# A change to a kernel

A Trainium2 kernel in raw Bass. Each change is traced through the code before it is run; then its result is given, and at the end why.

## The inputs

From the reference program:

~~~python
D_MODEL = 1024
BATCH = 1
SEQ = 256
DEPTH = 2
A_WIDTH = D_MODEL // 2
A_HEAD_DIM = 128
A_HEADS = A_WIDTH // A_HEAD_DIM
A_CHUNK = 64
B_WIDTH = D_MODEL - A_WIDTH
B_HEAD_DIM = 64
B_HEADS = B_WIDTH // B_HEAD_DIM
B_CONFIGS = ((128, 1), (512, 4), (2048, 16))
EVEN_IN = 5 * A_WIDTH + 3 * B_WIDTH
C_HEADS = 8
C_HEAD_DIM = D_MODEL // C_HEADS // 2
C_Q_BLOCK = 128
ODD_IN = 3 * D_MODEL
D_FF = 2816
N_EXPERTS = 8
TOP_K = 2
ROPE_THETA = 10000.0
LN_EPS = 1e-5
RMS_EPS = 1e-5
MASK_VALUE = -1e30
MIN_FORGET = 1e-30
DEEPNORM_ALPHA = (2 * DEPTH) ** 0.25
DEEPNORM_BETA = (8 * DEPTH) ** -0.25
N_EVEN = (DEPTH + 1) // 2
N_ODD = DEPTH // 2
F32 = jnp.float32
kernel_name = 'hybrid_hgrn2_dilated_diffattn_moe_encoder'
_drawn_inputs = setup_inputs
def setup_inputs(seed: int = 0) -> dict:
    key = jax.random.key(seed)
    keys = iter(jax.random.split(key, 32))
    D = D_MODEL
    beta = DEEPNORM_BETA
    def normal(shape, scale):
        return jax.random.normal(next(keys), shape, F32) * scale
    def gain(shape):
        return 1.0 + normal(shape, 0.02)
    even_cols = jnp.concatenate([jnp.ones((3 * A_WIDTH,), F32), jnp.full((A_WIDTH,), beta, F32),
                                 jnp.ones((A_WIDTH + 2 * B_WIDTH,), F32), jnp.full((B_WIDTH,), beta, F32)])
    odd_cols = jnp.concatenate([jnp.ones((2 * D,), F32), jnp.full((D,), beta, F32)])
    return {
        'x': normal((BATCH, SEQ, D), 1.0),
        'ev_w_in': normal((N_EVEN, D, EVEN_IN), D ** -0.5) * even_cols,
        'ev_lb_logits': normal((N_EVEN, A_WIDTH), 0.5),
        'ev_hgrn_norm': gain((N_EVEN, A_HEAD_DIM)),
        'ev_w_out': normal((N_EVEN, D, D), beta * D ** -0.5),
        'ev_ln1_g': gain((N_EVEN, D)),
        'ev_ln1_b': normal((N_EVEN, D), 0.02),
        'ev_w1': normal((N_EVEN, D, D_FF), beta * D ** -0.5),
        'ev_w3': normal((N_EVEN, D, D_FF), beta * D ** -0.5),
        'ev_w2': normal((N_EVEN, D_FF, D), beta * D_FF ** -0.5),
        'ev_ln2_g': gain((N_EVEN, D)),
        'ev_ln2_b': normal((N_EVEN, D), 0.02),
        'od_w_in': normal((N_ODD, D, ODD_IN), D ** -0.5) * odd_cols,
        'od_lambda': normal((N_ODD, 4, C_HEAD_DIM), 0.1),
        'od_subln': gain((N_ODD, 2 * C_HEAD_DIM)),
        'od_w_out': normal((N_ODD, D, D), beta * D ** -0.5),
        'od_ln1_g': gain((N_ODD, D)),
        'od_ln1_b': normal((N_ODD, D), 0.02),
        'od_router': normal((N_ODD, D, N_EXPERTS), D ** -0.5),
        'od_w1': normal((N_ODD, N_EXPERTS, D, D_FF), beta * D ** -0.5),
        'od_w3': normal((N_ODD, N_EXPERTS, D, D_FF), beta * D ** -0.5),
        'od_w2': normal((N_ODD, N_EXPERTS, D_FF, D), beta * D_FF ** -0.5),
        'od_ln2_g': gain((N_ODD, D)),
        'od_ln2_b': normal((N_ODD, D), 0.02),
    }
def setup_inputs(seed=0):
    import zlib
    import numpy as np
    out = dict(_drawn_inputs(seed))
    spreads = {}
    factors = {'ev_hgrn_norm': 8.0,
     'ev_ln2_g': 2.701,
     'od_lambda': 8.0,
     'od_subln': 37.427,
     'od_ln1_g': 7.564,
     'od_ln1_b': 16.445,
     'od_ln2_g': 22.649,
     'od_ln2_b': 23.264,
     'ev_ln2_b': 2.831}
    for name, (base, spread) in spreads.items():
        noise = np.random.default_rng([zlib.crc32(name.encode()), seed]).standard_normal(out[name].shape)
        drawn = base * np.exp(spread * noise) if base else spread * noise
        out[name] = __import__('jax').numpy.asarray(drawn.astype(out[name].dtype))
    for name, factor in factors.items():
        out[name] = (out[name] * factor).astype(out[name].dtype)
    return out
~~~

## The kernel

This version passes the check below. Parts that the changes do not touch are left out, as marked.

~~~python
import math
from contextlib import ExitStack
import numpy as np
import concourse.bass as bass
from concourse import mybir
ALU = mybir.AluOpType
ACT = mybir.ActivationFunctionType
AX_X = mybir.AxisListType.X
F32 = mybir.dt.float32
F32R = mybir.dt.float32r
U8 = mybir.dt.uint8
I32 = mybir.dt.int32
P = 128
S, D = 256, 1024
NT = S // P
KD = D // P
AH, AD = 4, 128
BH, BD = 8, 64
CH, CD = 8, 64
FF = 2816
KF = FF // P
NE = 8
# ... lines 23 to 32 left out
NB = 512
# ... lines 34 to 40 left out
G_DN = [[(3, NB)] * 4, [(3, NB), (3, NB), (2, NB), (2, NB)]]
# ... lines 42 to 73 left out
    before = np.broadcast_to((e[None, :] < e[:, None]).astype(np.float32).reshape(1, -1), (P, NE * NE))
# ... lines 75 to 81 left out
def trunk(nc, a, c, out):
    with ExitStack() as ctx:
        sem = lambda name: ctx.enter_context(nc.semaphore(name))
# ... lines 85 to 87 left out
        def at(name, shape, dt=F32, offset=None):
            size = int(np.prod(shape[1:])) * (1 if dt == U8 else 4)
            here = cur[0] if offset is None else offset
            if offset is None:
                cur[0] = here + (size + 31) // 32 * 32
            assert here + size <= top, (name, here + size, top)
            return nc.alloc_sbuf_tensor_at(name, shape, dt, offset=here), here + (size + 31) // 32 * 32
# ... lines 95 to 100 left out
        xT_at = cur[0]
# ... lines 102 to 104 left out
        ident, earlier, slots = small[:, 0, :], small[:, 1, :], small[:, 2, :]
# ... lines 106 to 111 left out
        before = own("before", [P, NE, NE])
# ... lines 113 to 119 left out
        ropeT, _ = at("ropeT", [P, 2, 512], F32, o)
# ... lines 121 to 130 left out
        qkT, q1 = at("qkT", [P, 8, S], F32, oB)
        zP = [at(f"zP{i}", [P, NT, S], F32, q1 + 2048 * i)[0] for i in range(2)]
        pT = [at(f"pT{i}", [P, NT, S], F32, q1 + 4096 + 2048 * i)[0] for i in range(2)]
# ... lines 134 to 136 left out
        hT_hi, f2 = at("hT_hi", [P, KF, S], F32R, f1)
        hT_lo, f3 = at("hT_lo", [P, KF, S], F32R, f2)
        silu, f4 = at("silu", [P, NT, NU], F32, f3)
        proj2, d1 = at("proj2", [P, NT, ODD_IN], F32, after_gains)
        qkT2, d2 = at("qkT2", [P, 16, S], F32, d1)
        eP = [at(f"eP{i}", [P, 2, NT, S], F32, d2 + 4096 * i)[0] for i in range(2)]
        aP = [at(f"aP{i}", [P, NT, S], F32, d2 + 8192 + 2048 * i)[0] for i in range(2)]
        aT = [at(f"aT{i}", [P, NT, S], F32, d2 + 12288 + 2048 * i)[0] for i in range(2)]
# ... lines 145 to 147 left out
        sq2 = proj2[:, :, D:D + 512].rearrange("p t (h c) -> p t h c", h=4)
        on2 = proj2[:, :, D + 512:2 * D].rearrange("p t (h c) -> p t h c", h=4)
        four_heads = lambda v: v[:].rearrange("p a b c -> p (a b c)").rearrange("p (t h c) -> p t h c", t=NT, h=4)
        sq0, on0 = four_heads(expE[0]), four_heads(qk2[0])
        xn, m2 = at("xn", [P, NT, D], F32, after_gains)
        xe_hi, m3 = at("xe_hi", [P, KD, P], F32R, m2)
        xe_lo, m4 = at("xe_lo", [P, KD, P], F32R, m3)
        h_e, m5 = at("h_e", [P, FF], F32, m4)
        hTe_hi, m6 = at("hTe_hi", [P, KF, P], F32R, m5)
# ... lines 157 to 164 stand in the diff
        route, m16 = at("route", [P, 12, NT, NE], F32, m13)
        cmp, m17 = at("cmp", [P, 2, NT, NE, NE], F32, m16)
# ... lines 167 to 176 stand in the diff
        hi_done, lo_done, tile_used = sem("hi_done"), sem("lo_done"), sem("tile_used")
        const_in, x_in, band_in, lb_in = sem("const_in"), sem("x_in"), sem("band_in"), sem("lb_in")
        lev_in, vec_in, gain_in, rope_in = (sem(n) for n in ("lev_in", "vec_in", "gain_in", "rope_in"))
        dve_link, pool_link = sem("dve_link"), sem("pool_link")
        t_ps, t_hi, t_lo = sem("t_ps"), sem("t_hi"), sem("t_lo")
        in_act, in_dve = sem("in_act"), sem("in_dve")
        ln_mv, ln_rstd = sem("ln_mv"), sem("ln_rstd")
        ln_gain, ln_done0, ln_done1, mix_done = sem("ln_gain"), sem("ln_done0"), sem("ln_done1"), sem("mix_done")
        up_silu, up_h = sem("up_silu"), sem("up_h")
        ht_ps, ht_hi, ht_lo = sem("ht_ps"), sem("ht_hi"), sem("ht_lo")
        g_sig, g_k, g_f, g_ln, g_hi, g_lo, g_lev = (sem(n) for n in ("g_sig", "g_k", "g_f", "g_ln", "g_hi", "g_lo", "g_lev"))
        gate_c = sem("gate_c")
        lb_e, lb_d = sem("lb_e"), sem("lb_d")
        rope_done = sem("rope_done")
        bt_ps, bt_act, bt_dve = sem("bt_ps"), sem("bt_act"), sem("bt_dve")
        b_s, b_nm, b_p, b_tp, b_te, b_av = (sem(n) for n in ("b_s", "b_nm", "b_p", "b_tp", "b_te", "b_av"))
        ht2_ps, ht2_act, ht2_dve = sem("ht2_ps"), sem("ht2_act"), sem("ht2_dve")
        e_ps, e_exp, e_qk, s_ps, s_ev, o_ps = (sem(n) for n in ("e_ps", "e_exp", "e_qk", "s_ps", "s_ev", "o_ps"))
        r_sq, r_ms, r_rs = (sem(n) for n in ("r_sq", "r_ms", "r_rs"))
        rope2_pool = sem("rope2_pool")
        lam_x = sem("lam_x")
# ... lines 198 to 205 stand in the diff
        ones_set, sub_in, lm_in, lam_s = sem("ones_set"), sem("sub_in"), sem("lm_in"), sem("lam_s")
        rows_done, out_sent = sem("rows_done"), sem("out_sent")
        def by_bank(xT, b):
            return xT[:, 4 * (b % 2):4 * (b % 2) + 4, (b // 2) * P:(b // 2 + 1) * P]
        def rawv(par, j, kc, n):
            return raw[GT * par + j][:, 0:kc * n].rearrange("p (k n) -> p k n", n=n)
        def load_group(sp, q, par, shapes, srcs, first=False):
            for j, ((kc, n), src) in enumerate(zip(shapes, srcs)):
                if not first:
                    sp.wait_ge(lo_done, 2 * GT * q + GT * (par - 2) + j + 1)
                sp.dma_start(rawv(par, j, kc, n), src).then_inc(raw_full[GT * par + j], 16)
        def split_hi(act, q, par, shapes, js=range(GT), first=False, in_late=False, after_late=False):
            for j in js:
# ... lines 219 to 223 left out
                if not first:
                    act.wait_ge(tile_used, 2 * GT * q + GT * (par - 1) + j + 1)
                src = late[j] if in_late else raw[GT * par + j]
                nc.scalar.copy(whi[j][:, 0:kc * n], src[:, 0:kc * n]).then_inc(hi_done, 1)
        def split_lo(dve, q, par, shapes, js=range(GT), in_late=False):
            for j in js:
# ... lines 230 to 232 left out
                nc.vector.tensor_tensor(wlo[j][:, 0:kc * n], src[:, 0:kc * n],
                                        whi[j][:, 0:kc * n].bitcast(F32), ALU.subtract).then_inc(lo_done, 1)
# ... lines 235 to 237 left out
        def tile_products(pe, q, par, j, kc, n, k0, lhs, outs, first_k, last_k):
            pe.wait_ge(lo_done, 2 * GT * q + GT * par + j + 1)
            hi, lo = lhs
            for kk in range(kc):
# ... lines 242 to 244 left out
                for ps, t0 in outs:
                    nc.tensor.matmul(ps, hi[:, k, t0:t0 + P], w_h, start=(k == first_k), stop=False)
                    nc.tensor.matmul(ps, hi[:, k, t0:t0 + P], w_l, start=False, stop=False)
                    last = nc.tensor.matmul(ps, lo[:, k, t0:t0 + P], w_h, start=False, stop=(k == last_k))
            last.then_inc(tile_used, 1)
# ... lines 250 to 272 left out
        TURNS = [(0, 4, 6, 3), (4, 4, 7, 4), (8, 4, 6, 5), (12, 4, 7, 6), (16, 3, 6, 7), (19, 3, 3, None)]
        TURN_AFTER = {after: g for g, (_, _, _, after) in enumerate(TURNS) if after is not None}
        GATHER_AFTER = 2
# ... lines 276 to 292 left out
        def _(sp):
# ... lines 294 to 344 left out
        def _(pool):
            n_link = [0]
            def link(ins):
                n_link[0] += 1
                ins.then_inc(pool_link, 1)
                pool.wait_ge(pool_link, n_link[0])
# ... lines 351 to 359 left out
            def add_bias(i):
                pool.wait_ge(ln_gain, i + 1)
                nc.gpsimd.tensor_tensor(x[:, 0, :], x[:, 0, :], gains[:, 1, :], ALU.add).then_inc(ln_done0, 1)
# ... lines 363 to 370 left out
            def rotate(src, t, tmp, done):
# ... lines 372 to 382 left out
                nc.gpsimd.tensor_tensor(half[:, :, 0, :], Ah[:, :, 0, :], Bh[:, :, 1, :], ALU.subtract).then_inc(done, 1)
                nc.gpsimd.tensor_tensor(half[:, :, 1, :], Ah[:, :, 1, :], Bh[:, :, 0, :], ALU.add).then_inc(done, 1)
# ... lines 385 to 395 left out
            for t in range(NT):
                link(nc.gpsimd.tensor_tensor(proj[:, t, GA:GA + 512], proj[:, t, GA:GA + 512],
                                             sga[:, t, :], ALU.mult))
                v = proj[:, t, GA:GA + 512].rearrange("p (h c) -> p h c", h=AH)
                nc.gpsimd.tensor_tensor(v, v, hnorm[:, None, :].broadcast_to([P, AH, AD]), ALU.mult).then_inc(gate_c, 1)
# ... lines 401 to 404 left out
            for u, (t, col) in enumerate((t, col) for t in range(NT) for col in (QB, KB)):
# ... lines 406 to 408 left out
            def rms_heads(r, on, gain, dst):
                pool.wait_ge(r_ms, r + 1)
                link(rsqrt(vec[:, 40:48], vec[:, 32:40], 1.0 / AD))
                rs = vec[:, 40:48].rearrange("p (t h) -> p t h", h=4)[:, :, :, None].broadcast_to([P, NT, 4, 128])
                link(nc.gpsimd.tensor_tensor(on, on, rs, ALU.mult))
                nc.gpsimd.tensor_tensor(dst.rearrange("p t (h c) -> p t h c", h=4), on, gain, ALU.mult).then_inc(heads_out, 1)
# ... lines 415 to 420 stand in the diff
            pool.dma_start(sub[:], a["od_subln"][0].partition_broadcast(P)).then_inc(sub_in, 16)
            pool.dma_start(lamv[:].rearrange("p a b -> p (a b)"),
                           a["od_lambda"][0].rearrange("a b -> (a b)").partition_broadcast(P)).then_inc(lm_in, 16)
            load_gains(2, "od_ln1_g", "od_ln1_b")
            for u, (col, t) in enumerate((col, t) for col in (0, D) for t in range(NT)):
                if t == 0:
                    pool.wait_ge(in_act, 10 + 2 * col // D)
                    pool.wait_ge(in_dve, 10 + 2 * col // D)
                if u:
                    pool.wait_ge(rope2_pool, 2 * u)
                rotate(proj2[:, t, col:col + D], t, rtP, rope2_pool)
            rms_heads(1, on2, sub[:, None, None, :].broadcast_to([P, NT, 4, 128]), proj2[:, :, 0:512])
            for t in range(NT):
                pool.wait_ge(r_ms, 3 + t)
                rsqrt(vec[:, 40 + 4 * t:44 + 4 * t], vec[:, 32 + 4 * t:36 + 4 * t], 1.0 / AD).then_inc(r_rs, 1)
            ln_rsqrt(2)
# ... lines 437 to 442 stand in the diff
            def transposed_hi(i):
                for b in range(4):
                    act.wait_ge(t_ps, 4 * i + b + 1)
                    nc.scalar.copy(by_bank(xT_hi, b), psum[:, 4 + b, :].rearrange("p (k s) -> p k s", s=P)).then_inc(t_hi, 1)
            def keep_square(sq, on, ready, value):
                act.wait_ge(ready, value)
                nc.scalar.copy(on, psum[:, 6:8, :].rearrange("p t (h c) -> p t h c", h=4)).then_inc(on_kept, 1)
# ... lines 450 to 452 left out
            split_hi(act, Q_IN, 0, G_SQ, first=True)
            def in_block(q, par, dst, col, nxt, to_end=True):
                split_hi(act, *nxt, G_SQ, js=EARLY)
                act.wait_ge(tile_used, group_used(q, par))
                nc.scalar.copy(dst[:, 0, bass.ds(col, NB)], psum[:, 2 * par, :]).then_inc(in_act, 1)
                if to_end:
                    split_hi(act, *nxt, G_SQ, js=LATE)
            def even_block(b):
                q, par = Q_IN + b // 2, b % 2
                nxt = (q, 1) if par == 0 else (q + 1, 0)
                in_block(q, par, proj, b * NB, nxt, to_end=b < 7)
# ... lines 464 to 471 left out
            nc.scalar.activation(sB[:], proj[:, :, ZF:ZF + 1024], ACT.Sigmoid, scale=-1.0).then_inc(g_sig, 1)
# ... lines 473 to 480 left out
            for b in range(5, 8):
                even_block(b)
                if b < 7:
                    for i in ((0, 1) if b == 5 else (2,)):
                        act.wait_ge(ht2_ps, 2 * i + 1)
                        nc.scalar.copy(hT[:, i, 0:2, :].rearrange("p h s -> p (h s)"), psum[:, 4 + 2 * i % 4, :]).then_inc(ht2_act, 1)
            act.wait_ge(g_ln, 1)
            for t in range(NT):
                nc.scalar.copy(xT_hi[:, 4 * t:4 * t + 4, :].rearrange("p k s -> p (k s)"), sA[:, t, :]).then_inc(g_hi, 1)
            split_hi(act, Q_OUT, 0, G_SQ, js=LATE)
            for n in range(2 * NL):
# ... lines 492 to 501 left out
                if n in (3, 5):
                    for u in (n - 3, n - 2):
                        act.wait_ge(s_ps, u + 1)
                        nc.scalar.copy(kept(u), psum[:, 4 + u % 2, :].rearrange("p (h i c) -> p h i c", h=2, i=2)).then_inc(s_ev, 1)
            for b in (0, 2):
                act.wait_ge(bt_ps, b + 1)
                nc.scalar.copy(qkT[:, 2 * b:2 * b + 2, :].rearrange("p k s -> p (k s)"), psum[:, b, :]).then_inc(bt_act, 1)
            keep_square(sq0, on0, o_ps, 1)
            def move_probs(h):
# ... lines 511 to 513 left out
                nc.scalar.copy(pT[h % 2][:].rearrange("p s t -> p (s t)"), psum[:, 4 + h % 2, :]).then_inc(b_te, 1)
# ... lines 515 to 536 left out
            def hidden_hi(g):
                act.wait_ge(ht_ps, g + 1)
                nc.scalar.copy(hT_hi[:, 2 * g:2 * g + 2, :].rearrange("p k s -> p (k s)"), psum[:, g % 4, :]).then_inc(ht_hi, 1)
# ... lines 540 to 555 left out
            def queries_keys(half):
                for b in (0, 2):
                    act.wait_ge(bt_ps, 4 + 4 * half + b + 1)
                    k0 = 8 * half + 2 * b
                    nc.scalar.copy(qkT2[:, k0:k0 + 2, :].rearrange("p k s -> p (k s)"), psum[:, 4 + b, :]).then_inc(bt_act, 1)
# ... lines 561 to 575 left out
            def move_maps(h):
# ... lines 577 to 579 left out
                nc.scalar.copy(aT[h % 2][:].rearrange("p s t -> p (s t)"), psum[:, 4 + h % 2, :]).then_inc(c_te, 1)
# ... lines 581 to 595 left out
            for b in range(3):
                act.wait_ge(t_ps, 20 + b + 1)
                nc.scalar.copy(by_bank(xT_f, b), psum[:, 4 + b, :].rearrange("p (k s) -> p k s", s=P)).then_inc(rx_act, 1)
            nc.scalar.copy(xn[:], x[:]).then_inc(xn_set, 1)
            act.wait_ge(m_d, 1)
            nc.scalar.activation(route[:, 4], route[:, 3], ACT.Exp).then_inc(m_ex, 1)
            def gather_hi(n):
# ... lines 603 to 614 stand in the diff
                nc.scalar.copy(hTe_hi[:, k0:k0 + kc, :].rearrange("p k s -> p (k s)"), psum[:, bank, 0:kc * P]).then_inc(m_thi, 1)
            def block_e(n, b, again=False):
                split_hi(act, *up_group(n, b + 1), up_shapes(b + 1), js=EARLY, after_late=again)
                act.wait_ge(tile_used, group_used(*up_group(n, b)))
                act.wait_ge(m_h, 8 * n + b + 1)
                nc.scalar.activation(silu_e[:, b % 2, :], psum[:, 2 * (b % 2), 0:NU], ACT.Silu).then_inc(m_silu, 1)
                split_hi(act, *up_group(n, b + 1), up_shapes(b + 1), js=LATE, after_late=again)
            def expert(n, last, again=False):
# ... lines 623 to 630 stand in the diff
                    gather_hi(n + 1)
                turn_hi(n, 5)
                split_hi(act, q0 + 4, 1, G_DN[1], after_late=again)
                split_hi(act, q0 + 5, 0, G_DN[0])
                for half in range(2):
                    if half:
                        split_hi(act, q0 + 5, 1, G_DN[1], in_late=last and not again, after_late=again)
# ... lines 638 to 650 stand in the diff
            expert(NE - 1, True)
            act.wait_ge(more_set, 1)
            flag = act.value_load(more[0:1, 0:1], min_val=0, max_val=1)
            with act.If(flag):
                with act.Fori(NE, 2 * NE) as n:
                    split_hi(act, q_moe(n), 0, G_UP)
                    gather_hi(n)
                    keep_map(n)
                    block_e(n, 0, again=True)
                    expert(n, True, again=True)
        @block.vector
        def _(dve):
            n_link = [0]
            def link(ins):
                n_link[0] += 1
                ins.then_inc(dve_link, 1)
                dve.wait_ge(dve_link, n_link[0])
            def transposed_lo(i):
                for b in range(4):
                    dve.wait_ge(t_hi, 4 * i + b + 1)
                    nc.vector.tensor_tensor(by_bank(xT_lo, b), psum[:, 4 + b, :].rearrange("p (k s) -> p k s", s=P),
                                            by_bank(xT_hi, b).bitcast(F32), ALU.subtract).then_inc(t_lo, 1)
            def residual(bank, half, t):
                v = x[:, t, half * NB:(half + 1) * NB]
                link(nc.vector.scalar_tensor_tensor(v, v, ALPHA, psum[:, bank + t, :], ALU.mult, ALU.add))
# ... lines 676 to 678 left out
            def normalize(i, t):
# ... lines 680 to 686 left out
                else:
                    link(ins)
                    nc.vector.tensor_tensor(v, v, gains[:, 1, :], ALU.add).then_inc(ln_done1, 1)
# ... lines 690 to 700 left out
            def sum_squares(r, sq):
                dve.wait_ge(r_sq, r + 1)
                nc.vector.tensor_reduce(vec[:, 32:40].rearrange("p (t h) -> p t h", h=4), sq, AX_X, ALU.add).then_inc(r_ms, 1)
            transposed_lo(0)
            split_lo(dve, Q_IN, 0, G_SQ)
            def in_block(q, par, dst, col, nxt, to_end=True):
                split_lo(dve, *nxt, G_SQ, js=EARLY)
                dve.wait_ge(tile_used, group_used(q, par))
                nc.vector.tensor_copy(dst[:, 1, bass.ds(col, NB)], psum[:, 2 * par + 1, :]).then_inc(in_dve, 1)
# ... lines 710 to 724 left out
            nc.vector.tensor_tensor(lbs[:, 0, :], lbs[:, 0, :], lbs[:, 0, :], ALU.subtract).then_inc(lb_d, 1)
# ... lines 726 to 733 left out
            nc.vector.tensor_tensor(sBv, sBv, one_lb, ALU.mult).then_inc(g_k, 1)
# ... lines 735 to 745 left out
            for t in range(NT):
                dve.wait_ge(g_hi, t + 1)
                nc.vector.tensor_tensor(xT_lo[:, 4 * t:4 * t + 4, :].rearrange("p k s -> p (k s)"), sA[:, t, :],
                                        xT_hi[:, 4 * t:4 * t + 4, :].rearrange("p k s -> p (k s)").bitcast(F32),
                                        ALU.subtract).then_inc(g_lo, 1)
# ... lines 751 to 793 left out
            for h in range(BH):
# ... lines 795 to 800 left out
                nc.vector.tensor_scalar(vec[:, 16 + 2 * h:18 + 2 * h], vec[:, 2 * h:2 * h + 2], -1.0, None,
                                        ALU.mult).then_inc(b_nm, 1)
# ... lines 803 to 823 left out
            def up_blocks(q, last=False):
                for par in range(2):
# ... lines 826 to 829 left out
                    nc.vector.tensor_tensor(h_nat[:, :, bass.ds(b * NU, NU)], silu[:],
                                            psum[:, 4 * par + 2:4 * par + 4, 0:NU], ALU.mult).then_inc(up_h, 1)
                    split_lo(dve, *nxt, js=LATE)
            def hidden_lo(g):
                dve.wait_ge(ht_hi, g + 1)
                dst = slice(2 * g, 2 * g + 2)
                nc.vector.tensor_tensor(hT_lo[:, dst, :].rearrange("p k s -> p (k s)"), psum[:, g % 4, :],
                                        hT_hi[:, dst, :].rearrange("p k s -> p (k s)").bitcast(F32),
                                        ALU.subtract).then_inc(ht_lo, 1)
# ... lines 839 to 860 left out
            nc.vector.tensor_reduce(vec[:, 88:90], lam4[:, :, 0, :], AX_X, ALU.add).then_inc(lam_s, 1)
# ... lines 862 to 875 left out
            def map_max(h):
# ... lines 877 to 880 left out
                nc.vector.tensor_scalar(vec[:, 16 + 4 * p:20 + 4 * p], vec[:, 4 * p:4 * p + 4], -(CD ** -0.5), None,
                                        ALU.mult).then_inc(c_mx, 1)
# ... lines 883 to 903 left out
            for t in range(NT):
                dve.wait_ge(r_sq, 3 + t)
                nc.vector.tensor_reduce(vec[:, 32 + 4 * t:36 + 4 * t], sq2[:, t], AX_X, ALU.add).then_inc(r_ms, 1)
            for t in range(NT):
# ... lines 908 to 910 left out
                nc.vector.tensor_tensor(proj2[:, t, 512:1024].rearrange("p (h c) -> p h c", h=4), on2[:, t],
                                        sub[:, None, :].broadcast_to([P, 4, 128]), ALU.mult).then_inc(mix_done, 1)
            transposed_lo(4)
            out_projection(2, Q_OUT2, (q_moe(0), 0, G_UP))
            LG, GTR, TOP, DIF, EXS, SEL, GATE, POS = range(8)
# ... lines 916 to 926 left out
            link(nc.vector.tensor_tensor(cmp[:, 1], cmp[:, 1], before[:, None, :, :].broadcast_to([P, NT, NE, NE]), ALU.mult))
            link(nc.vector.tensor_tensor(both(0), both(0), both(1), ALU.add))
            flat = lambda i: route[:, i].rearrange("p t e -> p (t e)")
            link(nc.vector.tensor_reduce(flat(GTR), cmp[:, 0].rearrange("p t a b -> p (t a) b"), AX_X, ALU.add))
            nc.vector.tensor_scalar(flat(SEL), flat(GTR), 2.0, None, ALU.is_lt).then_inc(m_sel, 1)
            link(nc.vector.tensor_reduce(route[:, TOP, :, 0], route[:, LG], AX_X, ALU.max))
            nc.vector.tensor_tensor(route[:, DIF], route[:, LG], route[:, TOP, :, 0:1].broadcast_to([P, NT, NE]),
                                    ALU.subtract).then_inc(m_d, 1)
            dve.wait_ge(m_ex, 1)
            dve.wait_ge(m_sel, 1)
            link(nc.vector.tensor_tensor(route[:, EXS], route[:, EXS], route[:, SEL], ALU.mult))
            link(nc.vector.tensor_reduce(route[:, TOP, :, 1], route[:, EXS], AX_X, ALU.add))
            link(nc.vector.reciprocal(route[:, TOP, :, 2], route[:, TOP, :, 1]))
            link(nc.vector.tensor_tensor(route[:, GATE], route[:, EXS], route[:, TOP, :, 2:3].broadcast_to([P, NT, NE]), ALU.mult))
            dve.wait_ge(m_pos, 1)
            link(nc.vector.tensor_scalar(flat(POS), psum[:, 1, 0:NT * NE], 1.0, None, ALU.add))
            link(nc.vector.tensor_tensor(flat(POS), flat(POS), flat(SEL), ALU.mult))
            for r in range(2):
                link(nc.vector.tensor_scalar(seat[:, :, r * NE:(r + 1) * NE], route[:, POS], -1.0 - r * P, None, ALU.add))
            def pick_tokens(n, e):
                for t in range(NT):
                    nc.vector.tensor_scalar(pick[:, t, :], slots, seat[:, t, bass.ds(n, 1)], None, ALU.is_equal)
                nc.vector.tensor_copy(gate_col[:], route[:, GATE, :, bass.ds(e, 1)].rearrange("p t e -> p (t e)")).then_inc(m_pick, 1)
            def gather_lo(n):
                for b in range(2):
                    dve.wait_ge(m_ga_hi, 2 * n + b + 1)
                    dst = slice(4 * b, 4 * b + 4)
# ... lines 954 to 963 stand in the diff
                nc.vector.tensor_tensor(hTe_lo[:, k0:k0 + kc, :].rearrange("p k s -> p (k s)"), psum[:, bank, 0:kc * P],
                                        hTe_hi[:, k0:k0 + kc, :].rearrange("p k s -> p (k s)").bitcast(F32),
                                        ALU.subtract).then_inc(m_tlo, 1)
            def block_e(n, b):
                split_lo(dve, *up_group(n, b + 1), up_shapes(b + 1), js=EARLY)
                dve.wait_ge(m_silu, 8 * n + b + 1)
                nc.vector.tensor_tensor(h_e[:, b * NU:(b + 1) * NU], silu_e[:, b % 2, :], psum[:, 2 * (b % 2) + 1, 0:NU],
                                        ALU.mult).then_inc(m_h, 1)
# ... lines 972 to 991 stand in the diff
                    gather_lo(n + 1)
                turn_lo(n, 5)
                split_lo(dve, q0 + 4, 1, G_DN[1])
                split_lo(dve, q0 + 5, 0, G_DN[0])
# ... lines 996 to 1020 stand in the diff
            dve.wait_ge(xn_set, 1)
            link(nc.vector.tensor_scalar(x[:], x[:], ALPHA, None, ALU.mult))
            block_e(0, 0)
            with dve.Fori(0, NE - 1) as n:
                expert(n, n, False)
            expert(NE - 1, NE - 1, True, end=True)
            statistics(1)
            flag = dve.value_load(more[0:1, 0:1], min_val=0, max_val=1)
# ... lines 1029 to 1041 stand in the diff
            link(nc.vector.memset(vec[:, 0:1], 0.0))
            for t in range(NT):
                mean_var(t)
            for t in range(NT):
                normalize(3, t)
        @block.tensor
        def _(pe):
            def transpose_chunks(src, ts=range(NT), norm=None, mixed=None):
                for t in ts:
# ... lines 1051 to 1054 left out
                    for kb in range(2):
                        for kk in range(4):
                            ins = nc.tensor.transpose(psum[:, 4 + 2 * t + kb, kk * P:(kk + 1) * P], src(4 * kb + kk, t), ident)
                        ins.then_inc(t_ps, 1)
            def last_group(q, shapes, k0s, lhs, bank, last_k):
                hi, lo = lhs
                for t in range(NT):
                    for j, (kc, n) in enumerate(shapes):
# ... lines 1063 to 1174 left out
            def b_scores(h):
# ... lines 1176 to 1180 left out
                rows = slice(BD * (h % 2), BD * (h % 2) + BD)
# ... lines 1182 to 1282 left out
            def map_scores(h):
# ... lines 1284 to 1287 left out
                for t in range(NT):
                    for m in range(2):
                        rows = slice(CD * m, CD * m + CD)
# ... lines 1291 to 1319 left out
            last_group(Q_OUT2, G_SQ, [2 * j for j in range(GT)], (xT_hi, xT_lo), 2, KD - 1)
            pe.wait_ge(rt_in, 16)
            for t in range(NT):
# ... lines 1323 to 1326 left out
                for k in range(KD):
                    ins = nc.tensor.matmul(psum[:, 0, t * NE:(t + 1) * NE], xT_f[:, k, t * P:(t + 1) * P], router[:, k, :],
                                           start=(k == 0), stop=(k == KD - 1))
            ins.then_inc(m_lg, 1)
            SEL = 5
            pe.wait_ge(m_sel, 1)
            pe.wait_ge(ones_set, 1)
            nc.tensor.matmul(psum[:, 1, 0:NE], earlier, route[:, SEL, 0, :], start=True, stop=True)
            nc.tensor.matmul(psum[:, 1, NE:2 * NE], ones[:], route[:, SEL, 0, :], start=True, stop=False)
            nc.tensor.matmul(psum[:, 1, NE:2 * NE], earlier, route[:, SEL, 1, :], start=False, stop=True)
# ... lines 1337 to 1350 stand in the diff
                    ins = nc.tensor.matmul(psum[:, 6, 0:1], pick[:, t, :], gate_col[:, t:t + 1],
                                           start=(t == 0), stop=(t == NT - 1))
                ins.then_inc(m_gt, 1)
            def turn_hidden_e(n, g):
                k0, kc, bank, _ = TURNS[g]
                for k in range(kc):
# ... lines 1357 to 1364 stand in the diff
                    nc.tensor.matmul(dst, put[:, t * P:(t + 1) * P], y_hi[:, cols], start=True, stop=False)
                    ins = nc.tensor.matmul(dst, put[:, t * P:(t + 1) * P], y_lo[:, cols], start=False, stop=True)
                ins.then_inc(m_sc, 1)
            def block_e(n, b):
                pe.wait_ge(m_h, 8 * n + b + 1)
                for j in range(GT):
                    tile_products(pe, *up_group(n, b), j, 4, NU, 4 * (j % 2), (xe_hi, xe_lo),
                                  [(psum[:, 2 * (b % 2) + j // 2, 0:NU], 0)], 0, KD - 1)
            def first_block(n):
# ... lines 1374 to 1401 stand in the diff
                                done = [g for g, (c0, _, _, _) in enumerate(TURNS) if c0 < k0 + kc]
                                pe.wait_ge(m_tlo, 6 * n + len(done))
                            tile_products(pe, q0 + 4 + half, part, j, kc, w, k0, (hTe_hi, hTe_lo),
                                          [(psum[:, 2 * half, :], 0)], 0, KF - 1)
# ... lines 1406 to 1426 stand in the diff
           "ev_ln2_g", "ev_ln2_b", "od_w_in", "od_lambda", "od_subln", "od_w_out", "od_ln1_g", "od_ln1_b", "od_router",
           "od_w1", "od_w3", "od_w2", "od_ln2_g", "od_ln2_b"]
def kernel(**inputs):
# ... lines 1430 to 1432 left out
    arrays, ins, consts = {}, {}, {}
    for name in _INPUTS:
        v = np.ascontiguousarray(inputs[name])
        arrays[f"in_{name}"] = v
        ins[name] = nc.dram_tensor(f"in_{name}", v.shape, mybir.dt.from_np(v.dtype), kind="ExternalInput").ap()
    for name, v in constants().items():
        arrays[f"const_{name}"] = v
        consts[name] = nc.dram_tensor(f"const_{name}", v.shape, mybir.dt.from_np(v.dtype), kind="ExternalInput").ap()
    out = nc.dram_tensor("out", (1, S, D), F32, kind="ExternalOutput").ap()
    trunk(nc, ins, consts, out)
    return run(nc, [arrays], core_ids=[0]).results[0]["out"]
~~~

## The check

Each version is built for the chip and then run in the instruction-level simulator with its race detector on. The run must end, and the outputs must be finite and agree with the reference within bounds. A version can fail by a data race, a semaphore race, a deadlock, NaN or inf, wrong values, a read of memory that it has not written, or a refusal by the build. The simulator fills memory that was never written with NaN and refuses most reads of bytes that still belong to an earlier tile. The race detector takes semaphore waits and drains, with what follows from them, as order. Queue order serves between TensorE's matmuls and transposes, except in the row-tile case below; on another engine it does not order a compute instruction's write after an earlier compute instruction's read, whatever the distance. It also counts as data races, when nothing orders them, two engines on one PSUM bank and 32-partition quadrant, reads included; two matmuls from different row tiles of one tiling mode into one bank and quadrant; and two Pool instructions in which different Q7 cores both read or both write the same 16 partitions, the cores being counted from each operand's start partition. A wait on an engine's compute instruction covers its earlier compute instructions. Most reads of SBUF or PSUM bytes last written under another tensor's name are refused, padding included.

## Change 1, to the kernel above

~~~diff
--- before.py
+++ after.py
@@ -157,8 +157,7 @@
         hTe_lo, m7 = at("hTe_lo", [P, KF, P], F32R, m6)
         silu_e, m8 = at("silu_e", [P, 2, NU], F32, m7)
         pick, m9 = at("pick", [P, NT, P], F32, m8)
-        put_next, m10 = at("put_next", [P, S], F32R, m9)
-        put, m11 = at("put", [P, S], F32R, m10)
+        put, m11 = at("put", [P, S], F32R, m9)
         y_hi, m12 = at("y_hi", [P, D], F32R, m11)
         y_lo, m13 = at("y_lo", [P, D], F32R, m12)
         xT_f, m14 = at("xT_f", [P, KD, S], F32, m5)
@@ -167,10 +166,18 @@
         ones, m19 = at("ones", [P, P], F32, m17)
         seat, m20 = at("seat", [P, NT, 2 * NE], F32, m19)
         gate_col, m21 = at("gate_col", [P, NT], F32, m20)
-        slot_gate, m22 = at("slot_gate", [P, 2], F32, m21)
+        slot_gate, m22 = at("slot_gate", [P, 1], F32, m21)
         more, m23 = at("more", [P, 1], I32, m22)
+        disp, m24 = at("disp", [P, 2, 2 * NT], F32, m23)
+        row_to, m25 = at("row_to", [P, 2 * NT], I32, m24)
+        row_from, m26 = at("row_from", [P, 2 * NT], I32, m25)
         late = [at(f"late{j}", [P, kc * n], F32, where)[0] for j, ((kc, n), where) in
-                enumerate(zip(G_DN[1], (xT_at, xT_at + 6144, xT_at + 12288, m23)))]
+                enumerate(zip(G_DN[1], (xT_at, xT_at + 6144, xT_at + 12288, m26)))]
+        y_out, m27 = at("y_out", [P, D], F32, m26 + 4096)
+        rows, _ = at("rows", [P, D], F32, m27)
+        sent = nc.dram_tensor("sent", (2 * NE * P, D), F32).ap()
+        done_rows = nc.dram_tensor("done_rows", (NE * P, D), F32).ap()
+        ZERO_ROW = (NE - 1) * P
         psum = ctx.enter_context(nc.psum_tensor("psum", [P, 8, 512], F32))
         raw_full = [sem(f"raw_full{i}") for i in range(RAW)]
         late_full = sem("late_full")
@@ -198,8 +205,10 @@
         c_s, c_mx, c_e, c_a, c_tp, c_te, c_av = (sem(n) for n in ("c_s", "c_mx", "c_e", "c_a", "c_tp", "c_te", "c_av"))
         rt_in, bf_in, rx_act, rx_dve, m_lg, m_sel, m_ex, m_d, m_pos, more_set, xn_set = (
             sem(n) for n in ("rt_in", "bf_in", "rx_act", "rx_dve", "m_lg", "m_sel", "m_ex", "m_d", "m_pos", "more_set", "xn_set"))
-        m_pick, m_ga, m_ga_hi, m_ga_lo, m_put_r, m_gt, m_cur = (
-            sem(n) for n in ("m_pick", "m_ga", "m_ga_hi", "m_ga_lo", "m_put_r", "m_gt", "m_cur"))
+        m_pick, m_ga, m_ga_hi, m_ga_lo, m_put_r, m_gt = (
+            sem(n) for n in ("m_pick", "m_ga", "m_ga_hi", "m_ga_lo", "m_put_r", "m_gt"))
+        zero_set, zero_out, m_idx, sent_out = (sem(n) for n in ("zero_set", "zero_out", "m_idx", "sent_out"))
+        rows_in, y_sent, back_in, back_used = (sem(n) for n in ("rows_in", "y_sent", "back_in", "back_used"))
         m_silu, m_h, m_tp, m_thi, m_tlo, m_yhi, m_ylo, m_sc, m_acc = (
             sem(n) for n in ("m_silu", "m_h", "m_tp", "m_thi", "m_tlo", "m_yhi", "m_ylo", "m_sc", "m_acc"))
         on_kept, heads_out = sem("on_kept"), sem("heads_out")
@@ -415,6 +424,11 @@
             rms_heads(0, on0, proj[:, :, GA:GA + 512].rearrange("p t (h c) -> p t h c", h=4), proj[:, :, 0:512])
             load_gains(0, "ev_ln1_g", "ev_ln1_b")
             ln_rsqrt(0)
+            nc.gpsimd.memset(rows[:], 0.0).then_inc(zero_set, 1)
+            pool.wait_ge(zero_set, 1)
+            pool.dma_start(sent[P:NE * P, :].rearrange("(r p) d -> p r d", p=P),
+                           rows[:, None, :].broadcast_to([P, NE - 1, D])).then_inc(zero_out, 16)
+            pool.dma_start(done_rows[ZERO_ROW:NE * P, :], rows[:]).then_inc(y_sent, 16)
             load_gains(1, "ev_ln2_g", "ev_ln2_b")
             ln_rsqrt(1)
             pool.wait_ge(ln_done1, 2)
@@ -437,6 +451,31 @@
             pool.wait_ge(ln_done1, 3)
             nc.gpsimd.memset(ones[:], 1.0).then_inc(ones_set, 1)
             load_gains(3, "od_ln2_g", "od_ln2_b")
+            pool.wait_ge(zero_out, 16)
+            pool.wait_ge(y_sent, 16)
+            pool.wait_ge(xn_set, 1)
+            pool.wait_ge(m_idx, 1)
+            for i in range(2 * NT):
+                pool.indirect_dma_start(sent, bass.IndirectOffsetOnAxis(ap=row_to[:, i:i + 1], axis=0),
+                                        xn[:, i % NT, :], None).then_inc(sent_out, 16)
+            pool.wait_ge(sent_out, 32 * NT)
+            def load_rows(e):
+                if e > 1:
+                    pool.wait_ge(m_ga, 2 * e)
+                pool.dma_start(rows[:], sent[e * P:(e + 1) * P, :]).then_inc(rows_in, 16)
+            load_rows(1)
+            for e in range(NE - 1):
+                if e + 2 < NE:
+                    load_rows(e + 2)
+                pool.wait_ge(m_yhi, 2 * e + 2)
+                pool.dma_start(done_rows[e * P:(e + 1) * P, :], y_out[:]).then_inc(y_sent, 16)
+            pool.wait_ge(y_sent, 16 * NE)
+            pool.wait_ge(m_ga, 2 * NE)
+            for i in range(2 * NT):
+                if i >= 2:
+                    pool.wait_ge(back_used, i - 1)
+                pool.indirect_dma_start(y_out[:] if i % 2 else rows[:], None, done_rows,
+                                        bass.IndirectOffsetOnAxis(ap=row_from[:, i:i + 1], axis=0)).then_inc(back_in, 16)
             ln_rsqrt(3)
         @block.scalar
         def _(act):
@@ -603,12 +642,10 @@
                 for b in range(2):
                     act.wait_ge(m_ga, 2 * n + b + 1)
                     nc.scalar.copy(xe_hi[:, 4 * b:4 * b + 4, :].rearrange("p k s -> p (k s)"), psum[:, 4 + b, :]).then_inc(m_ga_hi, 1)
-            def keep_map(n, first=False):
-                act.wait_ge(m_gt, n + 1)
-                if not first:
-                    act.wait_ge(m_cur, n)
-                nc.scalar.copy(put_next[:], psum[:, 6, 2 * P:4 * P]).then_inc(m_put_r, 1)
-                nc.scalar.copy(slot_gate[:, 0:1], psum[:, 6, 0:1]).then_inc(m_put_r, 1)
+            def keep_map(n):
+                act.wait_ge(m_gt, n - NE + 2)
+                nc.scalar.copy(put[:], psum[:, 6, 2 * P:4 * P]).then_inc(m_put_r, 1)
+                nc.scalar.copy(slot_gate[:], psum[:, 6, 0:1]).then_inc(m_put_r, 1)
             def turn_hi(n, g):
                 k0, kc, bank, _ = TURNS[g]
                 act.wait_ge(m_tp, 6 * n + g + 1)
@@ -623,8 +660,8 @@
                 q0 = q_moe(n)
                 for b in range(1, UB):
                     block_e(n, b, again)
-                    if b == GATHER_AFTER and not last:
-                        keep_map(n + 1)
+                    if b == GATHER_AFTER and last and not again:
+                        keep_map(n)
                     if b in TURN_AFTER:
                         turn_hi(n, TURN_AFTER[b])
                 if not last:
@@ -638,13 +675,16 @@
                         if not last:
                             split_hi(act, q0 + 6, 0, G_UP)
                     act.wait_ge(tile_used, group_used(q0 + 4 + half, 1))
-                    act.wait_ge(m_cur, n + 1)
-                    nc.scalar.activation(y_hi[:, half * NB:(half + 1) * NB], psum[:, 2 * half, :], ACT.Copy,
-                                         scale=slot_gate[:, 1:2]).then_inc(m_yhi, 1)
+                    cols = slice(half * NB, (half + 1) * NB)
+                    if last:
+                        act.wait_ge(m_put_r, 2 * (n - NE + 2))
+                        nc.scalar.activation(y_hi[:, cols], psum[:, 2 * half, :], ACT.Copy, scale=slot_gate[:]).then_inc(m_yhi, 1)
+                    else:
+                        act.wait_ge(y_sent, 16 * (n + 1))
+                        nc.scalar.copy(y_out[:, cols], psum[:, 2 * half, :]).then_inc(m_yhi, 1)
                 if not last:
                     block_e(n + 1, 0)
             gather_hi(0)
-            keep_map(0, first=True)
             block_e(0, 0)
             with act.Fori(0, NE - 1) as n:
                 expert(n, False)
@@ -954,10 +994,6 @@
                     nc.vector.tensor_tensor(xe_lo[:, dst, :].rearrange("p k s -> p (k s)"), psum[:, 4 + b, :],
                                             xe_hi[:, dst, :].rearrange("p k s -> p (k s)").bitcast(F32),
                                             ALU.subtract).then_inc(m_ga_lo, 1)
-            def make_current(n):
-                dve.wait_ge(m_put_r, 2 * n + 2)
-                nc.vector.tensor_copy(put[:], put_next[:].bitcast(F32))
-                nc.vector.tensor_copy(slot_gate[:, 1:2], slot_gate[:, 0:1]).then_inc(m_cur, 1)
             def turn_lo(n, g):
                 k0, kc, bank, _ = TURNS[g]
                 dve.wait_ge(m_thi, 6 * n + g + 1)
@@ -972,20 +1008,28 @@
                 split_lo(dve, *up_group(n, b + 1), up_shapes(b + 1), js=LATE)
             def add_half(n, half):
                 cols = slice(half * NB, (half + 1) * NB)
-                dve.wait_ge(m_sc, 2 * n + half + 1)
+                dve.wait_ge(m_sc, 2 * (n - NE + 1) + half + 1)
                 nc.vector.tensor_tensor(x[:, :, cols], x[:, :, cols], psum[:, 4 + 2 * half:6 + 2 * half, :],
                                         ALU.add).then_inc(m_acc, 1)
             def statistics(half):
-                dve.wait_ge(m_acc, 2 * NE + half)
+                dve.wait_ge(m_acc, 2 + half)
                 for t in range(NT):
                     nc.vector.bn_stats(stat[:, t, half, :], x[:, t, half * NB:(half + 1) * NB])
+            def add_rows(i):
+                t = i % NT
+                dve.wait_ge(back_in, 16 * (i + 1))
+                if i >= NT:
+                    dve.wait_ge(back_used, i + 1 - NT)
+                nc.vector.scalar_tensor_tensor(x[:, t, :], y_out[:] if i % 2 else rows[:], disp[:, 1, i:i + 1], x[:, t, :],
+                                               ALU.mult, ALU.add).then_inc(back_used, 1)
             def expert(n, e, last, end=False):
                 q0 = q_moe(n)
-                if not last:
-                    dve.wait_ge(m_gt, n + 1)
-                    pick_tokens(n + 1, e + 1)
+                if end:
+                    pick_tokens(n, e)
                 for b in range(1, UB):
                     block_e(n, b)
+                    if end and 3 <= b < 3 + 2 * NT:
+                        add_rows(b - 3)
                     if b in TURN_AFTER:
                         turn_lo(n, TURN_AFTER[b])
                 if not last:
@@ -996,25 +1040,41 @@
                 for half in range(2):
                     if half:
                         split_lo(dve, q0 + 5, 1, G_DN[1], in_late=end)
-                        add_half(n, 0)
+                        if last:
+                            if end:
+                                dve.wait_ge(back_used, 2 * NT)
+                            add_half(n, 0)
                         if end:
                             statistics(0)
                         if not last:
                             split_lo(dve, q0 + 6, 0, G_UP)
-                    cols = slice(half * NB, (half + 1) * NB)
-                    dve.wait_ge(m_yhi, 2 * n + half + 1)
-                    nc.vector.scalar_tensor_tensor(y_lo[:, cols], psum[:, 2 * half, :], slot_gate[:, 1:2],
-                                                   y_hi[:, cols].bitcast(F32), ALU.mult, ALU.subtract).then_inc(m_ylo, 1)
-                if not last:
+                    if last:
+                        cols = slice(half * NB, (half + 1) * NB)
+                        dve.wait_ge(m_yhi, 2 * n + half + 1)
+                        nc.vector.scalar_tensor_tensor(y_lo[:, cols], psum[:, 2 * half, :], slot_gate[:],
+                                                       y_hi[:, cols].bitcast(F32), ALU.mult, ALU.subtract).then_inc(m_ylo, 1)
+                if last:
+                    add_half(n, 1)
+                else:
                     block_e(n + 1, 0)
-                add_half(n, 1)
-                if not last:
-                    make_current(n + 1)
             pick_tokens(0, 0)
+            ROW, R0, EB = 8, 9, 11
+            nc.vector.tensor_scalar(route[:, EB, 0, :], slots[:, 0:NE], float(P), -1.0, ALU.mult, ALU.add)
+            link(nc.vector.tensor_scalar(flat(ROW), flat(POS), float(P), float((NE - 1) * P), ALU.is_gt, ALU.mult))
+            link(nc.vector.tensor_tensor(flat(ROW), flat(ROW), flat(POS), ALU.add))
+            link(nc.vector.tensor_tensor(route[:, ROW], route[:, ROW], route[:, EB, 0:1, :].broadcast_to([P, NT, NE]), ALU.add))
+            def by_rank(plane, i):
+                for r in range(2):
+                    ins = nc.vector.scalar_tensor_tensor(flat(R0 + r), flat(GTR), float(r), flat(plane), ALU.is_equal, ALU.mult)
+                link(ins)
+                link(nc.vector.tensor_reduce(disp[:, i, :], route[:, R0:R0 + 2].rearrange("p r t e -> p (r t) e"), AX_X, ALU.add))
+            by_rank(ROW, 0)
+            nc.vector.tensor_scalar(row_from[:], disp[:, 0, :], float(ZERO_ROW), None, ALU.min)
+            nc.vector.tensor_copy(row_to[:], disp[:, 0, :]).then_inc(m_idx, 1)
+            by_rank(GATE, 1)
             link(nc.vector.tensor_reduce(route[:, TOP, 0, 3:4], psum[:, 2, 0:NE], AX_X, ALU.max))
             nc.vector.tensor_scalar(more[:], route[:, TOP, 0, 3:4], float(P), None, ALU.is_gt).then_inc(more_set, 1)
             gather_lo(0)
-            make_current(0)
             nc.vector.memset(mv[:, 0, :], 0.0).then_inc(m_h, 1)
             nc.vector.memset(mv[:, 1, :], 0.0).then_inc(m_h, 1)
             nc.vector.memset(stat[:], 0.0).then_inc(m_acc, 1)
@@ -1029,13 +1089,12 @@
             with dve.If(flag):
                 with dve.Fori(0, NE) as e:
                     split_lo(dve, q_moe(e + NE), 0, G_UP)
-                    dve.wait_ge(m_gt, e + NE)
+                    dve.wait_ge(m_gt, e + 1)
                     pick_tokens(e + NE, e)
                     gather_lo(e + NE)
-                    make_current(e + NE)
                     block_e(e + NE, 0)
                     expert(e + NE, e, True)
-                dve.wait_ge(m_acc, 4 * NE + 1)
+                dve.wait_ge(m_acc, 2 * NE + 3)
                 for t in range(NT):
                     for half in range(2):
                         nc.vector.bn_stats(stat[:, t, half, :], x[:, t, half * NB:(half + 1) * NB])
@@ -1337,14 +1396,22 @@
             for t in range(NT):
                 ins = nc.tensor.matmul(psum[:, 2, 0:NE], ones[:], route[:, SEL, t, :], start=(t == 0), stop=(t == NT - 1))
             ins.then_inc(m_pos, 1)
-            def gather(n):
-                pe.wait_ge(m_pick, n + 1)
+            def gather(picks):
+                pe.wait_ge(m_pick, picks)
                 for k in range(KD):
                     for t in range(NT):
                         ins = nc.tensor.matmul(psum[:, 4 + k // 4, (k % 4) * P:(k % 4 + 1) * P],
                                                xn[:, t, k * P:(k + 1) * P], pick[:, t, :], start=(t == 0), stop=(t == NT - 1))
                     if k % 4 == 3:
                         ins.then_inc(m_ga, 1)
+            def turn_rows(n):
+                pe.wait_ge(rows_in, 16 * n)
+                for k in range(KD):
+                    ins = nc.tensor.transpose(psum[:, 4 + k // 4, (k % 4) * P:(k % 4 + 1) * P], rows[:, k * P:(k + 1) * P], ident)
+                    if k % 4 == 3:
+                        ins.then_inc(m_ga, 1)
+            def place(picks):
+                pe.wait_ge(m_pick, picks)
                 for t in range(NT):
                     ins = nc.tensor.transpose(psum[:, 6, 2 * P + t * P:3 * P + t * P], pick[:, t, :], ident)
                 for t in range(NT):
@@ -1357,8 +1424,7 @@
                     ins = nc.tensor.transpose(psum[:, bank, k * P:(k + 1) * P], h_e[:, (k0 + k) * P:(k0 + k + 1) * P], ident)
                 ins.then_inc(m_tp, 1)
             def scatter(n, half):
-                pe.wait_ge(m_ylo, 2 * n + half + 1)
-                pe.wait_ge(m_cur, n + 1)
+                pe.wait_ge(m_ylo, 2 * (n - NE + 1) + half + 1)
                 for t in range(NT):
                     dst = psum[:, 4 + 2 * half + t, :]
                     cols = slice(half * NB, (half + 1) * NB)
@@ -1374,28 +1440,28 @@
                 pe.wait_ge(m_ga_hi, 2 * n + 2)
                 pe.wait_ge(m_ga_lo, 2 * n + 2)
                 block_e(n, 0)
-            def expert(n, last):
+            def expert(n, last, end=False):
                 q0 = q_moe(n)
                 for b in range(1, UB):
                     block_e(n, b)
                     if b == GATHER_AFTER:
-                        pe.wait_ge(m_acc, 2 * n + 1)
                         if not last:
-                            gather(n + 1)
+                            turn_rows(n + 1)
+                        elif end:
+                            place(2)
                     if b in TURN_AFTER:
                         g = TURN_AFTER[b]
                         pe.wait_ge(m_h, 8 * n + b + 2)
-                        if g == 0 and not last:
-                            pe.wait_ge(m_put_r, 2 * n + 4)
+                        if g == 0 and last:
+                            pe.wait_ge(m_put_r, 2 * (n - NE + 2))
                         if g >= 2:
                             pe.wait_ge(m_tlo, 6 * n + g - 1)
                         turn_hidden_e(n, g)
                 for half in range(2):
                     for part in range(2):
                         if half and part:
-                            if not last:
-                                pe.wait_ge(m_ga_lo, 2 * n + 4)
-                            scatter(n, 0)
+                            if last:
+                                scatter(n, 0)
                         for j, (kc, w) in enumerate(G_DN[part]):
                             k0 = DN_K0[part][j]
                             if not half:
@@ -1406,21 +1472,25 @@
                             if not half and not part and j == 0:
                                 pe.wait_ge(m_h, 8 * n + 10)
                                 turn_hidden_e(n, 5)
-                if not last:
+                if last:
+                    scatter(n, 1)
+                else:
+                    pe.wait_ge(m_yhi, 2 * n + 1)
                     first_block(n + 1)
-                scatter(n, 1)
+                    pe.wait_ge(m_yhi, 2 * n + 2)
             pe.wait_ge(xn_set, 1)
-            gather(0)
+            gather(1)
             pe.wait_ge(more_set, 1)
             first_block(0)
             with pe.Fori(0, NE - 1) as n:
                 expert(n, False)
-            expert(NE - 1, True)
+            expert(NE - 1, True, end=True)
             flag = pe.value_load(more[0:1, 0:1], min_val=0, max_val=1)
             with pe.If(flag):
                 with pe.Fori(NE, 2 * NE) as n:
-                    pe.wait_ge(m_acc, 2 * n + 1)
-                    gather(n)
+                    pe.wait_ge(m_acc, 2 * n - 2 * NE + 3)
+                    gather(n - NE + 3)
+                    place(n - NE + 3)
                     first_block(n)
                     expert(n, True)
 _INPUTS = ["x", "ev_w_in", "ev_lb_logits", "ev_hgrn_norm", "ev_w_out", "ev_ln1_g", "ev_ln1_b", "ev_w1", "ev_w3", "ev_w2",
~~~

### Trace

1. The hunks in order.
 - Allocation: `put_next` goes, `slot_gate` becomes [P,1], and `disp`, `row_to`, `row_from`, `y_out`, `rows` and DRAM `sent`, `done_rows` arrive; `late[3]` moves to m26.
 - Semaphores: `m_cur` goes; `zero_set`, `zero_out`, `m_idx`, `sent_out`, `rows_in`, `y_sent`, `back_in`, `back_used` arrive.
 - Pool: zero fill, indirect scatter, row loads, result stores, indirect gathers.
 - ScalarE: `keep_map` only for the last expert and the overflow loop; others copy PSUM to `y_out`.
 - VectorE: `add_rows`, index arithmetic, gated half adds.
 - TensorE: `turn_rows`, `place`, scatter only when `last`.

2. Space. `late[3]` holds 2*512*4 = 4096 bytes at m26, so `y_out` at m26+4096 clears it. `rows` ends 8192 bytes past m26+4096. The removed `put_next` gives back 1024. Net growth is about 7.3 KiB; `top` and the base are left out, so the total cannot be formed.

3. `rows` early use. Pool memsets `rows` during the even layer, after `ln_rsqrt(0)`. Does another tile live at those bytes then? `proj2`, `qkT2`, `eP`, `aP`, `aT` start at `after_gains`, as does `xn`. `proj2` is 2*3072*4 = 24576 bytes, `qkT2` 16384, then 16384 more: 57344, plus left-out tiles. From `after_gains`: `xn` 8192, `xe_hi`/`xe_lo` 4096 each, `h_e` 11264, `hTe_hi`/`hTe_lo` 11264 each, making 50176. `silu_e` 2*NU*4, with NU=2816/8=352 giving 2816: 52992; `pick` 1024, `put` 1024, `y_hi`, `y_lo` 4096 each: 63232. `route` 768, `cmp` 1024, `ones` 512, `seat` 128, small tiles 32 each: about 65824 at m26. `y_out` starts near 69920 and `rows` near 74016, ending near 78112. The odd tiles printed end at 57344. Even-layer tiles such as `hT_hi` (22528 each) at `f1` have unprinted bases. `rows` lies above what is printed of the odd layer, but `expE`, `qk2` and the even layer's end are hidden; no printed overlap.

4. Reuse of `rows` name. The zero writes use `rows` as source of two DMAs; `pool.wait_ge(zero_out, 16)` and `pool.wait_ge(y_sent, 16)` precede `load_rows(1)`. If the even feed-forward tiles covered these bytes, the `rows` zeros would be clobbered, but the printed lines do not show it.

5. DRAM coverage. `sent[P:NE*P]` is zeroed: 7 blocks of 128, rows 128..1023. The source `rows[:, None, :]` is a step-0 repeat, which a DMA source may do. `sent` rows 0..127 are never zeroed; expert 0 is gathered by `gather(1)`, and `load_rows` runs only e=1..7. Good. Scatter waits for `zero_out`, ordering overlapped writes.

6. Indices. POS is 1-based for selected, else 0. ROW = POS + 896*(POS>128) + (128e-1), since EB = slots*128 - 1. That requires `slots[:, e]` = e, as `pick` compares slots with position minus one, so 0-based holds. For POS in 1..128: row 128e..128e+127. For POS 129..256: minimum 128e+128+896 = 128e+1024, maximum 128*7+1151 = 2047, within `sent`'s 2048 rows. Overflow rows do not collide with another expert's real rows. They can overlap only among overflow rows: expert e at 128e+1024..128e+1151, disjoint. Both ranks' 512 rows are unique.

7. Gather side. `row_from` = min(row, 896). Expert 7 has rows 896..1023, and all of those become ZERO_ROW = 896. Overflow rows become 896 too. `done_rows[896:1024]` holds zeros, so expert 7 gives zero here and is added by the scatter path, and overflow goes through the second loop. Experts 0..6 rows up to 895 remain. Consistent.

8. `by_rank`: GTR equals r for the token's rank, times ROW; unique if values do not tie. GTR counts greater plus tie-break by `before`, so ranks are distinct. The link covers the last write; VectorE waits for its instruction cover the earlier one. R0=9, R0+1=10, EB=11; `route` has 12 planes. `disp[:, i, :]` is 4 wide, order (r t), so i%NT is t. The reduce input "p r t e -> p (r t) e" is strided evenly: r step 16, t step 8. Good. `flat(POS)` reads come after the link on POS. Is `EB` ordered before its read? The two following links cover it.

9. Second `by_rank(GATE,1)` writes R0, R0+1 again: does the first reduce's read precede with a wait? It is linked. `row_to`/`row_from` read `disp[:, 0]`; the second reduce writes `disp[:, 1]`. Float to int32 conversion of whole numbers is exact. `disp[:,1]` is read by `add_rows` much later after a link.

10. Does `m_idx` cover `row_from`? The increment is on the later `row_to` copy, and a wait covers earlier ones. Yes.

11. Pool loop against ScalarE. `m_yhi` gets 2 per expert: expert e complete at 2e+2. Pool stores, raising `y_sent` by 16: initial 16 from zeros, expert e makes 16(e+2). ScalarE waits `y_sent >= 16*(n+1)`: n=0 needs 16 (zeros), n=1 needs 32 (expert 0 stored). Sharing: the zero DMA was waited for before the next. At the end `16*NE` = 128 = 16 + 7*16. Each store waits for `m_yhi` after the prior store's completion, so order holds.

12. `rows_in`: PE waits 16*n; `load_rows(1)` gives 16. In the loop, `load_rows(2)` at e=0 waits `m_ga >= 4`: gather(1) gives 2, `turn_rows(1)` gives 4. So only one load is in flight. e=5 loads 7, waiting `m_ga` 14. Does this block stores? At e=0 Pool waits for `turn_rows(1)`, in expert 0 block 2, before its `m_yhi`. Fine. Final `m_ga >= 16` is met by `turn_rows(7)` in expert 6.

13. `turn_rows` banks 4 and 5: readers of the earlier contents. `GATHER_AFTER` = 2; TURNS use 6 and 7, then 3. In the previous version `m_acc >= 2n+1` held bank 4-7 reuse; now banks 4, 5 were last read by `gather_lo`/`gather_hi`, covered by `first_block`'s `m_ga_hi`, `m_ga_lo`. Bank 6: `turn_hidden_e` g=0 after b=3 versus earlier readers, g=2 and g=4 of expert n-1: g=4 at bank 6 is read by `hTe_lo`, and the down product waits `m_tlo`. Closed.

14. Writes to `xe_hi` in `gather_hi(n+1)`: happens after b=7 products, as before: `m_ga` alone gates it, issued after the block loop where ScalarE has waited for group 7's `tile_used`. The placement is unchanged.

15. Bank 0 and 2 for down: for non-last, ScalarE reads bank 2*half into `y_out` with `m_yhi`. `first_block(n+1)` writes bank 0 and 1 after `m_yhi >= 2n+1`; bank 2 writes of block 1 after `m_yhi >= 2n+2`. VectorE no longer reads them. Closed. Bank 3 holds g=5, read by `m_tlo`, and the down product that reads chunk 19 waits for it.

16. Last expert, n=7: `place(2)` waits `m_pick` 2, given by `pick_tokens(7,7)` at VectorE's expert start. `pick` and `gate_col` overwrite: expert 0's `pick` was read by `gather(1)`; VectorE saw completion through `gather_lo(0)` waits. `gate_col` from pick 1 had no reader. `place` writes bank 6; bank 6's previous readers are through `m_tlo`, and `m_gt` 1. `keep_map(7)` waits 7-8+2 = 1. `m_put_r` >= 2 before g=0. Good.

17. Scatter for n=7: `m_ylo >= half+1`; banks 4,5 then 6,7. `add_half` waits `m_sc >= half+1`. `m_acc`: memset 1, then 2, 3. `statistics(0)` waits 2, `statistics(1)` 3. Overflow n=8: PE waits 2*8-16+3 = 3; n=9 waits 5; the final is 3+16 = 19 = 2*8+3. `m_gt` e+1: for e=0, 1, which already holds after `place(2)`; `keep_map(8)` waits 2. `m_pick` for n=8 is 3. `m_put_r` wait at n=8: 4. Scatter n=8: 2+half+1. Good.

18. `add_rows(i)` at b=3..6: UB is 8, so b runs 1..7. `back_in` 16(i+1): are two gathers in flight on one semaphore? Pool issues i=0 and i=1 without a wait between them. VectorE waits `back_in >= 16` for i=0, and the second DMA's engine increments can fill that count before the first has landed. The Trainium skill's DMA page says exactly this of two DMAs sharing one semaphore. SWDGE has all 16 engines post independently, and nothing else orders gather 0 before that wait. Does something close it? Only `i >= 2` waits on `back_used, i-1`; i=0 and i=1 stay concurrent, and i=2 issues after `back_used` 1 while i=1 may be in flight. Hence the wait for 16 can be met by different increments.

19. Four scatters share `sent_out` too, but only the total 64 is waited for. Their rows are disjoint. That closes. `raw_full` style loads use one semaphore per slot, the passing discipline.

20. Weighing: the values and counts agree, and `x` is ordered by `back_used`. Does Pool queue order repair step 18? The skill's DMA page states completion is not ordered even on one engine or queue. The riskiest place is the intermediate `back_in` wait, present on every schedule since both gathers are issued back to back. The forecast is a semaphore race, reached when expert 7's rows are gathered back.

Verdict before the run: it fails with a semaphore race (chance of passing: 15 in 100).

### Result

The version failed with a semaphore race.

~~~text
SemaphoreRace: DVE (I-4333) waits for semaphore $202 back_in >= 16, which can be met by Pool (I-1281) (incremented it to 16) and also by Pool (I-1284) (incremented it to 32): on hardware the wait may pass after either.
~~~

## Trying a fix

Step 18 found it: `add_rows(0)` waits `back_in >= 16`, and the two gathers that Pool issues unwaited, I-1281 and I-1284, both add 16. Each buffer, `rows` and `y_out`, needs its own semaphore, since at most one gather per buffer is in flight.

~~~diff
--- before.py
+++ after.py
@@ -209,5 +209,6 @@
             sem(n) for n in ("m_pick", "m_ga", "m_ga_hi", "m_ga_lo", "m_put_r", "m_gt"))
         zero_set, zero_out, m_idx, sent_out = (sem(n) for n in ("zero_set", "zero_out", "m_idx", "sent_out"))
-        rows_in, y_sent, back_in, back_used = (sem(n) for n in ("rows_in", "y_sent", "back_in", "back_used"))
+        rows_in, y_sent, back_used = (sem(n) for n in ("rows_in", "y_sent", "back_used"))
+        back_in = [sem(f"back_in{i}") for i in range(2)]
         m_silu, m_h, m_tp, m_thi, m_tlo, m_yhi, m_ylo, m_sc, m_acc = (
             sem(n) for n in ("m_silu", "m_h", "m_tp", "m_thi", "m_tlo", "m_yhi", "m_ylo", "m_sc", "m_acc"))
@@ -476,5 +477,5 @@
                     pool.wait_ge(back_used, i - 1)
                 pool.indirect_dma_start(y_out[:] if i % 2 else rows[:], None, done_rows,
-                                        bass.IndirectOffsetOnAxis(ap=row_from[:, i:i + 1], axis=0)).then_inc(back_in, 16)
+                                        bass.IndirectOffsetOnAxis(ap=row_from[:, i:i + 1], axis=0)).then_inc(back_in[i % 2], 16)
             ln_rsqrt(3)
         @block.scalar
@@ -1018,5 +1019,5 @@
             def add_rows(i):
                 t = i % NT
-                dve.wait_ge(back_in, 16 * (i + 1))
+                dve.wait_ge(back_in[i % 2], 16 * (i // 2 + 1))
                 if i >= NT:
                     dve.wait_ge(back_used, i + 1 - NT)
~~~

Gathers 0 and 2 now raise one semaphore to 16 and 32, and gathers 1 and 3 the other. Gather i+2 starts only after `back_used` i+1, which follows the wait for gather i, so no wait can be met early. The patch costs one more semaphore, and `$202` leaves room below 256. The other shared counts are ordered or waited for in total. What remains is a fault hidden behind the first, such as the early `rows` zeros over unprinted even-layer tiles. Chance of passing: 83 in 100.

The patched version passed the check.

The run confirms that the data loads and waits pass in the simulator with a semaphore per buffer; the patched version was not run on a chip. The patch cures the fault. It adds no order between gathers 0 and 1, which may still overlap, and costs one semaphore. The forecast's doubt about the early `rows` zeros rested on left-out even-layer lines, and the run reported no fault there.

## Why change 1 failed

The rule that decides the case is in the message. The Trainium skill's DMA page gives the hardware side: the 16 increments of a DMA come from engines that finish independently, so two DMAs in flight on one semaphore can fill a wait before the first has landed. A chip would be harmed too: `add_rows(0)` could read `rows` with parts still stale (not run). Before the change these lines did not exist: no indirect DMA fetched rows to be added to `x`.

The trace in hindsight. The forecast was right. Step 18 decided it, with the right pair (i=0 and i=1) and the right wait.

Step 2 has the net growth slightly wrong: 8288 bytes are added and 1024 given back, which makes 7264 bytes, about 7.1 KiB. Step 3 leaves its total at m26 32 bytes low, since six small tiles of 32 bytes precede it, so its addresses from m26 on are low by as much. Step 20 says that expert 7's rows are gathered back; the gathers are consumed during expert 7 and fetch rows of experts 0 to 6, since expert 7's indices become `ZERO_ROW`, as step 7 says. None of these touches the verdict.

Steps 2, 3 and 4 rested on left-out bases and `top`. The pass of the patched version settles for the simulator that the space fits and that `rows` keeps its bytes. It also supports the index and count arithmetic of steps 6, 7 and 17 on the paths that the run took; whether it entered the overflow loop is not shown.

To carry over. When several DMAs can be in flight on one completion semaphore, check whether a consumer awaits an intermediate count. Such a wait is safe only if each increment that it does not count is ordered after the wait or after the increments that it counts. Otherwise give each slot in flight its own semaphore, wait for the total, or issue the later DMA only after the earlier one has landed.
